# A change to a kernel

A Trainium2 kernel in raw Bass. Each change is traced through the code before it is run; then its result is given, and at the end why.

## The inputs

From the reference program:

~~~python
D_MODEL = 1024
BATCH = 1
SEQ = 512
DEPTH = 2
D_MIX = D_MODEL
CHUNK = 128
A_GROUPS = 4
A_WIDTH = D_MIX // 4
A_HEAD = A_WIDTH // A_GROUPS
B_GROUPS = 4
B_WIDTH = D_MIX // 4
CONV_W = 3
C_HEADS = 4
C_WIDTH = D_MIX // 2
C_HEAD = C_WIDTH // C_HEADS
ROPE_BASE = 10000.0
D_PROJ = 2 * A_WIDTH + 3 * B_WIDTH + 4 * C_WIDTH
D_FF = 2816
MACARON = 0.5
EPS = 1e-6
N_EVEN = (DEPTH + 1) // 2
N_ODD = DEPTH // 2
POOL_DIM = D_MODEL // 2
POOL_WINDOWS = (2, 4, 8, 16)
N_POOL_GROUPS = len(POOL_WINDOWS)
POOL_GROUP_DIM = POOL_DIM // N_POOL_GROUPS
MLA_HEADS = 8
QK_NOPE_DIM = 64
QK_ROPE_DIM = 32
QK_DIM = QK_NOPE_DIM + QK_ROPE_DIM
V_HEAD_DIM = 64
Q_LORA_RANK = 256
KV_LORA_RANK = 128
Q_BLOCK = 128
EVEN_IN_DIM = POOL_DIM + Q_LORA_RANK + KV_LORA_RANK + QK_ROPE_DIM
EVEN_MIX_DIM = POOL_DIM + MLA_HEADS * V_HEAD_DIM
LRU_WIDTH = D_MODEL
LRU_HEADS = 4
LRU_HEAD_DIM = LRU_WIDTH // LRU_HEADS
CONV_WIDTH = 4
LRU_C = 8.0
MEM_TOKENS = 256
MEM_HEADS = 4
RMS_EPS = 1e-6
def setup_inputs(seed=0):
    out = dict(first_inputs(seed))
    for name, value in second_inputs(seed + 1).items():
        if name != "x":
            out[name + "_2"] = value
    return out
def setup_inputs(seed=0):
    import zlib
    import numpy as np
    out = dict(_drawn_inputs(seed))
    spreads = {}
    factors = {'ev_norm_2': 4.138,
     'ev_pool_scale_2': 4.693,
     'ev_q_norm_2': 8.0,
     'ev_kv_norm_2': 8.0,
     'od_norm_2': 4.72,
     'od_b_rgate_2': 8.0,
     'od_b_igate_2': 8.0,
     'xa_norm_x_2': 8.0,
     'xa_norm_mem_2': 8.0,
     'ffn_norm_2': 3.138,
     'final_norm_2': 2.792}
    for name, (base, spread) in spreads.items():
        noise = np.random.default_rng([zlib.crc32(name.encode()), seed]).standard_normal(out[name].shape)
        drawn = base * np.exp(spread * noise) if base else spread * noise
        out[name] = __import__('jax').numpy.asarray(drawn.astype(out[name].dtype))
    for name, factor in factors.items():
        out[name] = (out[name] * factor).astype(out[name].dtype)
    return out
~~~

## The kernel

This version passes the check below. Parts that the changes do not touch are left out, as marked.

~~~python
from contextlib import ExitStack
import numpy as np
import concourse.bass as bass
from concourse import mybir
F32 = mybir.dt.float32
F32R = mybir.dt.float32r
I32 = mybir.dt.int32
ALU = mybir.AluOpType
ACT = mybir.ActivationFunctionType
AX = mybir.AxisListType
P = 128
SEQ = 512
D = 1024
KD = D // P
NB = SEQ // P
# ... lines 16 to 18 left out
EPS = 1e-6
UNIT = KD * P
SLOTS = 4
AHEAD = 2
MEM = 256
# ... lines 24 to 28 left out
NOPE = 64
ROPE = 32
QK = NOPE + ROPE
XH = 4
LRU_HEADS = 4
LRU_C = 8.0
F_STAGE = (0, 2, 3, 5, 8, 11)
# ... lines 36 to 40 left out
def column_plan():
    layer = {}
    at = 0
# ... lines 44 to 49 left out
    at = 0
    for name, n in (("first", 8), ("final1", 8), ("qn", 2), ("kvn", 1), ("pool", 4), ("od", 8),
                    ("cw", 32), ("cb", 8), ("br", 8), ("bi", 8), ("lam", 8), ("xax", 16), ("xam", 16),
                    ("ffn", 16), ("final2", 8), ("freq", 1), ("sign", 1)):
# ... lines 54 to 58 left out
def unit_order():
# ... lines 60 to 67 left out
    def memory(a):
        for h in range(XH):
            out.extend((kind, a, h, j) for kind in ("xq", "xk", "xv") for j in range(2))
        out.extend(("xo", a, m) for m in range(KD))
# ... lines 72 to 91 left out
SHARED = {
# ... lines 93 to 108 left out
    "start_vector": "zero blocks gains",
}
SEMAPHORE = {event: name for name, events in SHARED.items() for event in events.split()}
class Signals:
# ... lines 113 to 119 left out
    def tick(self, name, *event, by=1):
        of = SEMAPHORE.get(name, name)
        self.counts[of] = self.counts.get(of, 0) + by
        self.values[(name, *event)] = self.counts[of]
        return self.handle(of), by
    def at(self, name, *event):
        return self.handle(SEMAPHORE.get(name, name)), self.known[(name, *event)] if self.known else 1
class Memory:
    def __init__(self, nc, ctx):
# ... lines 129 to 132 left out
        self.gxh, self.gxl = sb("gxh", KD * SEQ, F32R), sb("gxl", KD * SEQ, F32R)
        self.raw = [sb(f"raw{r}", UNIT) for r in range(SLOTS)]
        self.whi = [sb(f"whi{r}", UNIT, F32R) for r in range(SLOTS)]
        self.wlo = [sb(f"wlo{r}", UNIT, F32R) for r in range(SLOTS)]
        self.R, self.acc = sb("R", SEQ), sb("acc", SEQ)
        self.sq, self.xs, self.sd = sb("sq", SEQ), sb("xs", SEQ), sb("sd", SEQ)
        self.ones, self.ident = sb("ones", P), sb("ident", P)
        self.lcols = [sb(f"lcol{l}", LCOL["all"]) for l in range(DEPTH)]
        self.rcol = sb("rcol", RCOL["all"])
# ... lines 142 to 147 stand in the diff
        self.m3 = self.mixer3_tiles()
    def sb(self, name, cols, dt=F32):
        return self.stack.enter_context(self.nc.sbuf_tensor(name, [P, cols], dt))
    def group(self, prefix, table):
        out = {}
        for name, cols, dt in table:
# ... lines 154 to 205 left out
    def rc(self, name, j=0, n=1):
        return self.rcol[:, RCOL[name] + j:RCOL[name] + j + n]
    def lc(self, l, name, j=0, n=1):
        return self.lcols[l][:, LCOL[name] + j:LCOL[name] + j + n]
def seq(t, k, n=SEQ):
    return t[:, k * n:(k + 1) * n]
def gain_after(M, i):
    if i == -1:
        return lambda m: M.rc("first", m)
    for l in range(DEPTH):
        if i == F_STAGE[2 * l]:
# ... lines 217 to 219 left out
        if i == F_STAGE[2 * l + 1]:
            return lambda m: M.lc(l, "next", m)
    name, at = {6: ("xax", 0), 7: ("ffn", 0), 8: ("od", 0), 9: ("xax", 8), 10: ("ffn", 8), 11: ("final2", 0)}[i]
    return lambda m: M.rc(name, at + m)
LENS = [SEQ - P * i for i in range(NB)]
OFFS = [sum(LENS[:i]) for i in range(NB)]
# ... lines 226 to 229 left out
def tensor_program(pe, S, M):
    bank = M.bank
    holds = {}
    ring = [0]
    def claim(b, *emptied):
        if b in holds:
            pe.wait_ge(*S.at(*holds[b]))
        holds[b] = emptied
        return bank[b]
    def next_bank(*emptied):
        ring[0] += 1
        return claim((ring[0] - 1) % 4, *emptied)
    def unit(key, out, pairs, first=True, last=True, arrive=None):
# ... lines 243 to 251 left out
        for k, (h, l) in enumerate(pairs):
            mm = pe.matmul(out, seq(lo, k, P), h, start=False, stop=last and k == len(pairs) - 1)
        mm.then_inc(*S.tick("used", u))
    gx = [(seq(M.gxh, k), seq(M.gxl, k)) for k in range(KD)]
# ... lines 256 to 261 left out
        return pe.matmul(out, lo[:, cols], h, start=False, stop=last)
    def open_unit(key):
        u = U[key]
        pe.wait_ge(*S.at("hi", u))
        pe.wait_ge(*S.at("lo", u))
        return u
    def total(emptied, of, n=SEQ):
# ... lines 269 to 276 stand in the diff
        per = len(keys) // KD
        for m in range(KD):
            b = next_bank("xs", i, m)
# ... lines 280 to 299 stand in the diff
        i, T = M1_STAGE[l], M.m1[l]
        for j in range(4):
            project(("m1", l, j), next_bank("ga", l, j)[:, :], i if j == 0 else None)
            if j == 0:
                norm(i)
                pe.wait_ge(*S.at("blocks"))
            if j == 2:
                for n in range(2):
                    b = claim(4 + n, "csq", l, n)
                    pe.wait_ge(*S.at("gelu", l, n))
                    pe.matmul(b[:, :], M.blocks[:, :], seq(T["vg"], n), start=True, stop=True).then_inc(
                        *S.tick("mean", l, n))
        for n in range(2):
            b = claim(4 + n, "vroot", l, n)
            pe.wait_ge(*S.at("csq", l, n))
            pe.matmul(b[:, :], M.blocks[:, :], seq(T["vtg"], n), start=True, stop=True).then_inc(*S.tick("var", l, n))
        def head_variance(h):
            b = claim(4, "hroot", l, h)
            pe.wait_ge(*S.at("rsq", l, h))
            pe.matmul(b[:, :], M.ones[:, :], T["rsq"][:, :], start=True, stop=True).then_inc(*S.tick("hvar", l, h))
        for h in range(C_HEADS):
# ... lines 321 to 325 left out
            b4 = claim(4, "vtok", l, h)
            pe.wait_ge(*S.at("vT", l, h))
            pe.wait_ge(*S.at("centring", l))
            for n in range(NB):
                mm = pe.matmul(seq(b4, n, P), seq(T["vT"], n, P), T["centring"][:, :], start=True, stop=True)
            mm.then_inc(*S.tick("vturn", l, h))
# ... lines 332 to 334 left out
            for n, (b, o) in enumerate(((5, 0), (6, 0), (7, 0), (7, 256))):
                if n < 3:
                    claim(b, "sm", l, h, min(n, 2) if n < 2 else 3)
                mm = pe.matmul(bank[b][:, o:o + LENS[n]], seq(T["kr"], n, P), T["qr"][:, n * P:SEQ], start=True, stop=True)
                if n != 2:
                    mm.then_inc(*S.tick("score1", l, h, n))
            b4 = claim(4, "ret", l, h)
            for n in range(NB):
                pe.wait_ge(*S.at("sm", l, h, n))
                mm = pe.matmul(b4[:, n * P:SEQ], seq(T["vtok"], n, P), T["sm"][:, OFFS[n]:OFFS[n] + LENS[n]],
                               start=n == 0, stop=n == NB - 1)
            mm.then_inc(*S.tick("inner", l, h))
        head_variance(C_HEADS - 1)
        for j in range(2):
            b = claim(6 + j, "vtg", l, j)
            pe.wait_ge(*S.at("vn", l, j))
            for n in range(NB):
                tr = pe.transpose(seq(b, n, P), T["vg"][:, j * SEQ + n * P:j * SEQ + (n + 1) * P], M.ident[:, :])
            tr.then_inc(*S.tick("gturn", l, j))
        pe.wait_ge(*S.at("ws", l))
        for j in range(2):
            b = claim(4 + j, "gbias", l, j)
            pe.wait_ge(*S.at("vtg", l, j))
            for k in range(2):
                for n in range(NB):
                    c = j * SEQ + n * P + k * 64
                    mm = pe.matmul(b[k * 64:k * 64 + 64, n * P:(n + 1) * P], T["vtg"][:, c:c + 64],
                                   seq(T["ws"], 2 * j + k, P), start=True, stop=True)
            mm.then_inc(*S.tick("gmix", l, j))
# ... lines 364 to 369 left out
    def mixer2():
        T = M.m2
        project(("m2", 0), next_bank("c", 2)[:, :], M2_STAGE)
        norm(M2_STAGE)
# ... lines 374 to 376 left out
        project(("m2", 4), claim(4, "ub", 0)[:, :])
        pe.wait_ge(*S.at("total", 2))
        total(("Rn", 0), seq(T["K"], 0)).then_inc(*S.tick("fsum"))
        project(("m2", 5), claim(5, "ub", 1)[:, :])
        project(("m2", 6), claim(6, "ub", 2)[:, :])
# ... lines 382 to 392 left out
        for n in range(NB):
# ... lines 394 to 398 left out
            mm = pe.matmul(b[:, :], T["cl2"][:, ts], M.whi[u % SLOTS][:, wide], start=False, stop=True)
            mm.then_inc(*S.tick("kv_up", MLA_HEADS + n) if n < NB - 1 else S.tick("used", u))
        u = open_unit(("poolw",))
        for j in range(4):
            b = next_bank("pool_lo", j)
            pe.wait_ge(*S.at("pooled", j))
            mm = product3(b[:, :], u, slice(j * P, (j + 1) * P), seq(T["yh"], j), seq(T["yl"], j), True, True)
        mm.then_inc(*S.tick("used", u))
        for j in (0, 1):
            pe.wait_ge(*S.at("latent", j))
        for half in range(2):
            u = open_unit(("qup", half))
            for e in range(4):
                b = next_bank(*(("rot_a", half), ("rot_b", half), ("qnope", half, 1), ("qnope", half, 3))[e])
                for k in range(2):
                    mm = product3(b[:, :], u, slice((2 * e + k) * P, (2 * e + k + 1) * P), T[f"ch{k}"][:, :],
                                  T[f"cl{k}"][:, :], k == 0, k == 1)
                mm.then_inc(*S.tick("q_up", half, e) if e < 3 else S.tick("used", u))
        b = claim(7, "off")
        pe.transpose(b[:, 0:P], M.causal[:, :], M.ident[:, :]).then_inc(*S.tick("turned_mask"))
# ... lines 419 to 436 left out
        def values(h):
# ... lines 438 to 440 left out
            for j in range(NB):
                pe.wait_ge(*S.at("pt2", h, j))
                mm = pe.matmul(b[0:64, j * P:SEQ], seq(T[f"Vs{n}"], j, NOPE),
                               T[f"pt{n}"][:, COL_AT[j]:COL_AT[j] + SEQ - j * P], start=j == 0, stop=j == NB - 1)
            mm.then_inc(*S.tick("pv2", h))
# ... lines 446 to 455 left out
    def memory(a):
        i, T = XA_STAGE[a], M.xa[a]
        norm(i)
        mp = [(seq(T["mh"], k, MEM), seq(T["ml"], k, MEM)) for k in range(KD)]
        def head_tiles(h):
# ... lines 461 to 465 left out
            if h % 2 == 0:
                pe.wait_ge(*S.at("macc", a))
                total(("mroot", a, h), M.acc[:, 0:MEM], MEM).then_inc(*S.tick("msum", a, h))
# ... lines 469 to 472 left out
            b = claim(6, "Vh", a, h)
            for j in range(2):
                pe.wait_ge(*S.at("VT", a, h, j))
            for s in range(2):
                for j in range(2):
                    tr = pe.transpose(seq(b, 2 * s + j, P), T["VT"][:, j * MEM + s * P:j * MEM + (s + 1) * P],
                                      M.ident[:, :])
            tr.then_inc(*S.tick("xvturn", a, h))
        def scores(h):
# ... lines 482 to 484 left out
            for n in range(NB):
                b = claim(4 + n // 2, "exp3", a, h, n + 1) if n % 2 == 0 else b
                for j in range(2):
                    mm = pe.matmul(seq(b, n % 2, MEM), T["Qh"][:, j * SEQ + n * P:j * SEQ + (n + 1) * P],
                                   seq(T["Kh"], j, MEM), start=j == 0, stop=j == 1)
                if n % 2:
                    mm.then_inc(*S.tick("score3", a, h, n // 2))
        def values(h):
            for n in range(NB):
                pe.wait_ge(*S.at("pn3", a, h, n))
            for s in range(2):
                b = claim(6 + s, "pt3", a, h, s)
                for n in range(NB):
                    tr = pe.transpose(seq(b, n, P), T[f"pr{h % 2}"][:, n * MEM + s * P:n * MEM + (s + 1) * P],
                                      M.ident[:, :])
                tr.then_inc(*S.tick("turn3", a, h, s))
            for j in range(2):
# ... lines 502 to 505 left out
                for s in range(2):
                    mm = pe.matmul(b[:, :], T[f"Vh{h % 2}"][:, s * MEM + j * P:s * MEM + (j + 1) * P], seq(T["pt"], s),
                                   start=s == 0, stop=s == 1)
                mm.then_inc(*S.tick("pv3", a, h, j))
# ... lines 510 to 516 left out
        residual(i, [("xo", a, m) for m in range(KD)], [(seq(T["yh"], k), seq(T["yl"], k)) for k in ALL_Y],
                 [("y3", a, k) for k in ALL_Y])
    def mixer3():
        T = M.m3
        def gate_products(h):
# ... lines 522 to 524 left out
            for o in range(4):
                b = claim(4 + o, "sig", h, o)
                for k in range(2):
                    mm = product3(b[:, :], u, slice((2 * o + k) * P, (2 * o + k + 1) * P), seq(T[f"xh{n}"], k),
                                  seq(T[f"xl{n}"], k), k == 0, k == 1)
            mm.then_inc(*S.tick("used", u))
        norm(M3_STAGE)
        for h in (0, 2):
            for e in range(2):
                for j in range(2):
                    project(("m3x", h + e, j), next_bank("xp", h + e, j)[:, :],
                            M3_STAGE if (h, e, j) == (0, 0, 0) else None)
            for e in range(2):
                gate_products(h + e)
                for j in range(2):
# ... lines 540 to 546 stand in the diff
        ffn(2 * l)
        mixer1(l)
        ffn(2 * l + 1)
    mixer2()
    memory(0)
    ffn(4)
# ... lines 553 to 559 stand in the diff
        if u >= NU:
            return
        r = u % SLOTS
        act.wait_ge(*S.at(f"loaded{r}", u))
        if u >= SLOTS:
            act.wait_ge(*S.at("used", u - SLOTS))
        act.activation(M.whi[r][:, :], M.raw[r][:, :], ACT.Copy).then_inc(*S.tick("hi", u))
    def ahead(key):
# ... lines 568 to 574 stand in the diff
        for m in range(KD):
            for j in range(per):
                ahead(keys[m * per + j])
            act.wait_ge(*S.at("xs", i, m))
            act.wait_ge(*S.at("acc", i, m - 1))
            act.activation(M.sq[:, :], M.xs[:, :], ACT.Square).then_inc(*S.tick("sq", i, m))
    def fresh():
        act.wait_ge(*S.at("rcol"))
        for m in range(KD):
# ... lines 584 to 592 stand in the diff
            ahead(("gate", f, m))
            if m == 0:
                root(i)
            ahead(("up", f, m))
            act.wait_ge(*S.at("a", f, m))
            if m:
# ... lines 599 to 601 left out
    def mixer1(l):
        i, T = M1_STAGE[l], M.m1[l]
        act.wait_ge(*S.at("gx", i - 1, KD - 1))
        for t, src in ((T["ct"], T_in["cos"]), (T["sn"], T_in["sin"]), (T["dk"], T_in["decay"]),
                       (T["ws"], T_in["ws"][l]), (T["bs"], T_in["bs"][l])):
            act.dma_start(t[:, :], src).then_inc(*S.tick("tables", l, by=16))
        for j in range(4):
            ahead(("m1", l, j))
            if j == 0:
                root(i)
# ... lines 612 to 614 left out
            if j == 2:
                for n in range(2):
                    act.wait_ge(*S.at("centred", l, n))
                    act.activation(seq(T["vtg"], n), seq(T["vg"], n), ACT.Square).then_inc(*S.tick("csq", l, n))
        for n in range(2):
            act.wait_ge(*S.at("var", l, n))
            act.activation((T["kr"], T["qr"])[n][:, :], bank[4 + n][:, :], ACT.Sqrt, bias=EPS, scale=1.0 / 64).then_inc(
                *S.tick("vroot", l, n))
        def head_root(h):
# ... lines 624 to 626 left out
            act.activation(T["inv"][:, :], bank[4][:, :], ACT.Sqrt, bias=EPS, scale=1.0 / P).then_inc(
                *S.tick("hroot", l, h))
        for h in range(C_HEADS):
# ... lines 630 to 637 left out
            act.activation(T["vtok"][:, :], bank[4][:, :], ACT.Copy).then_inc(*S.tick("vtok", l, h))
# ... lines 639 to 646 left out
            act.activation(T["rsq"][:, :], T["ret"][:, :], ACT.Square).then_inc(*S.tick("rsq", l, h))
        head_root(C_HEADS - 1)
        for j in range(2):
            act.wait_ge(*S.at("gturn", l, j))
            act.activation(seq(T["vtg"], j), bank[6 + j][:, :], ACT.Copy).then_inc(*S.tick("vtg", l, j))
# ... lines 652 to 654 left out
    def mixer2():
        T = M.m2
        act.wait_ge(*S.at("gx", M2_STAGE - 1, KD - 1))
        act.dma_start(T["pos"][:, :], T_in["pos"]).then_inc(*S.tick("pos2", by=16))
        act.dma_start(T["inv"][:, :], T_in["invcnt"]).then_inc(*S.tick("pos2", by=16))
# ... lines 660 to 663 left out
        root(M2_STAGE)
        ahead(("m2", 1))
        ahead(("m2", 2))
        for j in range(KD):
            act.activation(seq(T["K"], j), seq(M.x, j), ACT.Square, scale=M.rc("final1", j)).then_inc(*S.tick("fsq", j))
# ... lines 669 to 671 left out
        act.activation(M.sq[:, :], M.sq[:, :], ACT.Sqrt, bias=EPS, scale=1.0 / D).then_inc(*S.tick("Rn_root"))
# ... lines 673 to 675 left out
        act.activation(T["ub0"][:, 0:SEQ], seq(T["Q"], 6), ACT.Square).then_inc(*S.tick("csq2", 2))
# ... lines 677 to 682 left out
        for j in range(2):
            act.wait_ge(*S.at("c", j))
            act.activation(T[f"ub{1 + j}"][:, 0:SEQ], seq(T["Q"], 4 + j), ACT.Square).then_inc(*S.tick("csq2", j))
        act.wait_ge(*S.at("kvsum"))
        act.wait_ge(*S.at("rstd", M2_STAGE))
        act.activation(M.sd[:, :], bank[7][:, :], ACT.Sqrt, bias=EPS, scale=1.0 / P).then_inc(*S.tick("kvroot"))
        act.wait_ge(*S.at("qsum"))
        act.wait_ge(*S.at("kv_rstd"))
        act.activation(M.sd[:, :], bank[7][:, :], ACT.Sqrt, bias=EPS, scale=0.5 / P).then_inc(*S.tick("qroot"))
# ... lines 692 to 699 left out
        for h in range(MLA_HEADS):
            act.wait_ge(*S.at("kv_up", h))
            act.activation(T["K"][0:64, h * SEQ:(h + 1) * SEQ], bank[h_bank(h)][0:64, :], ACT.Copy).then_inc(
                *S.tick("knope", h))
        for n in range(NB):
            act.wait_ge(*S.at("kv_up", MLA_HEADS + n) if n < NB - 1 else S.at("used", U[("kvup",)]))
            act.activation(seq(T["V"], n), bank[4 + n % 2][:, :], ACT.Copy).then_inc(*S.tick("V", n))
        ahead(("poolw",))
        act.wait_ge(*S.at("used", U[("poolw",)]))
        for j in range(4):
            act.activation(seq(T["yh"], j), bank[p_bank(j)][:, :], ACT.Copy, scale=M.rc("pool", j)).then_inc(
# ... lines 711 to 728 left out
        scale = QK ** -0.5
        def exponentials(h):
# ... lines 731 to 734 left out
            for i in range(NB):
                act.activation(T[f"pr{n}"][:, ROW_AT[i]:ROW_AT[i] + WIDE[i]], bank[i][:, 0:WIDE[i]], ACT.Exp,
                               bias=T[f"mx{n}"][:, i:i + 1], scale=scale, accum_out=T[f"sums{n}"][:, i:i + 1]).then_inc(
# ... lines 738 to 752 left out
    def memory(a):
# ... lines 754 to 756 left out
        act.dma_start(T["mem"][:, :].rearrange("p (k t) -> p k t", k=KD),
                      T_in["memT"].rearrange("(k p) t -> p k t", p=P)).then_inc(*S.tick("mem", a, by=16))
        scale = (D // XH) ** -0.5
        def head_tiles(h):
            for j in range(2):
                ahead(("xq", a, h, j))
            if h % 2 == 0:
                act.wait_ge(*S.at("msum", a, h))
                act.wait_ge(*S.at("m_rstd", a, h - 2) if h else S.at("rstd", i))
                act.activation(M.sd[:, 0:MEM], bank[7][:, 0:MEM], ACT.Sqrt, bias=EPS, scale=1.0 / D).then_inc(
# ... lines 767 to 773 left out
            act.activation(T[f"Vh{h % 2}"][:, :], bank[6][:, :], ACT.Copy).then_inc(*S.tick("Vh", a, h))
        def exponentials(h):
# ... lines 776 to 778 left out
            for s in range(2):
                act.wait_ge(*S.at("mx3", a, h, s))
                for e in range(2):
                    m = 2 * s + e
                    act.activation(seq(T[f"pr{n}"], m, MEM), seq(bank[4 + s], e, MEM), ACT.Exp,
                                   bias=T[f"mx{n}"][:, m:m + 1], scale=scale,
                                   accum_out=T[f"sums{n}"][:, m:m + 1]).then_inc(*S.tick("exp3", a, h, m))
        def turned(h):
            if h:
                act.wait_ge(*S.at("pv3", a, h - 1, 1))
            for s in range(2):
                act.wait_ge(*S.at("turn3", a, h, s))
                act.activation(seq(T["pt"], s), bank[6 + s][:, :], ACT.Copy).then_inc(*S.tick("pt3", a, h, s))
# ... lines 792 to 798 left out
        residual(i, [("xo", a, m) for m in range(KD)])
    def mixer3():
        T = M.m3
        root(M3_STAGE)
        act.wait_ge(*S.at("gx", M3_STAGE - 1, KD - 1))
        act.dma_start(T["pos"][:, :], T_in["pos"]).then_inc(*S.tick("pos3", by=16))
        act.wait_ge(*S.at("lam", "ready"))
        act.activation(T["lt"][:, 0:8], T["lt"][:, 0:8], ACT.Exp, scale=-1.0).then_inc(*S.tick("lam_exp"))
# ... lines 807 to 811 left out
        def recurrence(h):
# ... lines 813 to 817 left out
            for j in range(2):
                act.activation(seq(T["rr"], j), bank[4 + j][:, :], ACT.Sigmoid,
                               bias=T["hc"][:, 2 * n + j:2 * n + j + 1]).then_inc(*S.tick("sig", h, j))
            for j in range(2):
                act.activation(seq(T["ii"], j), bank[6 + j][:, :], ACT.Sigmoid,
                               bias=T["hc"][:, 4 + 2 * n + j:5 + 2 * n + j]).then_inc(*S.tick("sig", h, 2 + j))
# ... lines 824 to 828 left out
            for j in range(2):
                act.activation(seq(T["aa"], j), seq(T["rr"], j), ACT.Exp, scale=-1.0).then_inc(*S.tick("decayed", h, j))
            for j in range(2):
                act.wait_ge(*S.at("decayed", h, j))
                act.activation(seq(T["rr"], j), seq(T["aa"], j), ACT.Square).then_inc(*S.tick("a2", h, j))
            for j in range(2):
                act.wait_ge(*S.at("w", h, j))
                act.activation(seq(T["uu"], j), seq(T["uu"], j), ACT.Sqrt).then_inc(*S.tick("mult", h, j))
# ... lines 837 to 854 left out
            ahead(("m3w", h + 1))
            ahead(("m3g", h + 1, 0))
            ahead(("m3g", h + 1, 1))
            recurrence(h + 1)
        residual(M3_STAGE, [("o3", m) for m in range(KD)])
    for m in range(0, KD, 2):
# ... lines 861 to 868 stand in the diff
        mixer1(l)
        ffn(2 * l + 1)
    mixer2()
    memory(0)
    ffn(4)
# ... lines 874 to 884 stand in the diff
    def next(self):
        self.n += 1
        return (self.n - 1) % 4
    def many(self, n):
        return [self.next() for _ in range(n)]
def bank_plan():
# ... lines 891 to 894 left out
    def residual(i):
        for m in range(KD):
            out["xs", i, m] = ring.next()
    for l in range(DEPTH):
        ffn(2 * l)
        residual(F_STAGE[2 * l])
# ... lines 901 to 908 left out
        residual(F_STAGE[2 * l + 1])
# ... lines 910 to 920 left out
    for a in range(2):
        if a:
            ffn(4)
            residual(F_STAGE[4])
# ... lines 925 to 938 left out
    residual(F_STAGE[5])
# ... lines 940 to 947 left out
def vector_program(dve, S, M):
    bank = M.bank
    def at_bank(*key):
        return bank[BANK[key]]
    def rstd(i):
        dve.wait_ge(*S.at("root", i))
        dve.reciprocal(M.R[:, :], M.sd[:, :]).then_inc(*S.tick("rstd", i))
    def used(*key):
        return S.at("used", U[key])
    def residual(i, last, scale):
        gain = gain_after(M, i)
        dve.wait_ge(*S.at("sum", i))
        dve.memset(M.acc[:, :], 0.0).then_inc(*S.tick("acc", i, -1))
        for m in range(KD):
            dve.wait_ge(*used(*last(m)))
            dve.wait_ge(*S.at("acc", i, m - 1))
            if i == M2_STAGE:
                dve.wait_ge(*S.at("x_scaled", m))
            elif i:
                dve.wait_ge(*S.at("x", i - 1, m))
            else:
                dve.wait_ge(*S.at(f"x_tile{m}"))
# ... lines 970 to 977 stand in the diff
            dve.wait_ge(*S.at("sq", i, m))
            dve.tensor_tensor(M.acc[:, :], M.acc[:, :], M.sq[:, :], ALU.add).then_inc(*S.tick("acc", i, m))
    def fresh():
        dve.wait_ge(*S.at("rcol"))
        for m in range(KD):
# ... lines 983 to 988 stand in the diff
            if m == 0:
                rstd(i)
                dve.wait_ge(*S.at("rstd", i))
            dve.wait_ge(*used("gate", f, m))
            if m:
                dve.wait_ge(*S.at("silu", f, m - 1))
            dve.tensor_tensor(T["a"][:, :], at_bank("a", f, m)[:, :], M.R[:, :], ALU.mult).then_inc(*S.tick("a", f, m))
# ... lines 996 to 998 left out
            dve.tensor_tensor(T["u"][:, :], at_bank("u", f, m)[:, :], M.R[:, :], ALU.mult).then_inc(*S.tick("u", f, m))
# ... lines 1000 to 1008 left out
    def mixer1(l):
# ... lines 1010 to 1015 left out
        dve.wait_ge(*S.at("fill", "ones"))
        dve.wait_ge(*S.at("masks", "ident"))
        dve.wait_ge(*S.at("masks", "causal"))
        dve.scalar_tensor_tensor(T["centring"][:, :], M.ones[:, :], -1.0 / P, M.ident[:, :], ALU.mult, ALU.add).then_inc(
            *S.tick("centring", l))
        dve.memset(T["z"][:, 0:2], 0.0).then_inc(*S.tick("z0", l))
        for j in range(4):
            if j == 0:
                rstd(i)
                dve.wait_ge(*S.at("rstd", i))
# ... lines 1026 to 1028 left out
            dve.tensor_tensor(T["ga"][:, :], at_bank("ga", l, j)[:, :], M.R[:, :], ALU.mult).then_inc(*S.tick("ga", l, j))
# ... lines 1030 to 1034 left out
            if j == 1:
                dve.tensor_tensor(T["ct"][:, :], T["ct"][:, :], M.R[:, :], ALU.mult).then_inc(*S.tick("rot_table", l))
                dve.tensor_tensor(T["sn"][:, :], T["sn"][:, :], M.R[:, :], ALU.mult).then_inc(*S.tick("rot_table", l))
            if j == 2:
                for n in range(2):
                    dve.wait_ge(*S.at("mean", l, n))
                    dve.scalar_tensor_tensor(seq(T["vg"], n), bank[4 + n][:, :], -1.0 / 64, seq(T["vg"], n), ALU.mult,
                                             ALU.add).then_inc(*S.tick("centred", l, n))
        for n in range(2):
            t = (T["kr"], T["qr"])[n]
            dve.wait_ge(*S.at("vroot", l, n))
            dve.reciprocal(t[:, :], t[:, :]).then_inc(*S.tick("vinv", l, n))
# ... lines 1047 to 1050 left out
        def finish_head(h):
            tile = 4 + h
            dve.wait_ge(*S.at("hroot", l, h))
            dve.reciprocal(T["inv"][:, :], T["inv"][:, :]).then_inc(*S.tick("hinv", l, h))
# ... lines 1055 to 1060 left out
        def rotate(h, e, out):
# ... lines 1062 to 1072 left out
            dve.tensor_tensor(out[:, :], out[:, :], T["t1"][:, :], ALU.add).then_inc(*S.tick("rope", l, h, e))
        dve.wait_ge(*S.at("rot_table", l))
        for h in range(C_HEADS):
# ... lines 1076 to 1078 left out
            dve.tensor_tensor(T["vT"][:, :], at_bank("vT", l, h)[:, :], M.R[:, :], ALU.mult).then_inc(*S.tick("vT", l, h))
# ... lines 1080 to 1088 left out
            dve.tensor_tensor(T["ga"][:, :], at_bank("gg", l, h)[:, :], M.R[:, :], ALU.mult).then_inc(*S.tick("gg", l, h))
# ... lines 1090 to 1100 left out
            dve.tensor_scalar(T["ret"][:, :], bank[4][:, :], 1.0, None, ALU.mult).then_inc(*S.tick("ret", l, h))
        for j in range(2):
            dve.wait_ge(*S.at("gmix", l, j))
            bias = seq(T["bs"], j, P)[:, None, :].to_broadcast([P, NB, P])
# ... lines 1105 to 1107 left out
            dve.tensor_tensor(T["ga"][:, :].rearrange("p (n t) -> p n t", n=NB),
                              bank[4 + j][:, :].rearrange("p (n t) -> p n t", n=NB), bias, ALU.add).then_inc(
# ... lines 1110 to 1116 left out
        for j in range(2):
# ... lines 1118 to 1121 left out
            dve.tensor_tensor(cg[:, :], at_bank("cg", l, j)[:, :], M.R[:, :], ALU.mult).then_inc(*S.tick("cg", l, j))
            dve.wait_ge(*S.at("cg", l, j))
            dve.tensor_tensor(cg[:, :], cg[:, :], M.R[:, :], ALU.mult).then_inc(*S.tick("cg2", l, j))
# ... lines 1125 to 1129 left out
            for n in (1, 2):
                dve.wait_ge(*S.at("cv", l, j, n - 1))
                dve.scalar_tensor_tensor(cg[:, :], z[:, n:n + SEQ], M.lc(l, "conv", 2 * n + j), cg[:, :], ALU.mult,
                                         ALU.add).then_inc(*S.tick("cv", l, j, n))
            dve.wait_ge(*S.at("cv", l, j, 2))
            dve.tensor_tensor(cg[:, :], cg[:, :], M.R[:, :], ALU.mult).then_inc(*S.tick("cvR", l, j))
# ... lines 1136 to 1141 left out
    def mixer2():
# ... lines 1143 to 1152 left out
        dve.tensor_scalar(angle, angle, M.rc("freq"), None, ALU.mult).then_inc(*S.tick("angle", 1))
        dve.wait_ge(*S.at("angle", 1))
        dve.tensor_scalar(whole, angle, 1.0 / TWO_PI, 12582912.0, ALU.mult, ALU.add).then_inc(*S.tick("angle", 2))
        dve.wait_ge(*S.at("angle", 2))
        dve.tensor_scalar(whole, whole, -12582912.0, None, ALU.add).then_inc(*S.tick("angle", 3))
        for n, part in enumerate((p1, p2, p3)):
            dve.wait_ge(*S.at("angle", 3 + n))
            dve.scalar_tensor_tensor(angle, whole, -part, angle, ALU.mult, ALU.add).then_inc(*S.tick("angle", 4 + n))
# ... lines 1161 to 1272 left out
        yf, scale = tmp, QK ** -0.5
# ... lines 1274 to 1340 left out
    def memory(a):
        i, T = XA_STAGE[a], M.xa[a]
        scale = (D // XH) ** -0.5
# ... lines 1344 to 1349 left out
        sq = T["pr0"]
# ... lines 1351 to 1387 left out
        def soften(h):
# ... lines 1389 to 1398 left out
            dve.reciprocal(T[f"sums{n}"][:, :], T[f"sums{n}"][:, :]).then_inc(*S.tick("recip3", a, h))
# ... lines 1400 to 1425 left out
    def mixer3():
# ... lines 1427 to 1435 left out
        dve.tensor_scalar(w, e, 2.0, None, ALU.add).then_inc(*S.tick("lam", 2))
        dve.wait_ge(*S.at("lam", 2))
        dve.reciprocal(w, w).then_inc(*S.tick("lam", 3))
# ... lines 1439 to 1444 left out
        for n in (15, 13, 11, 9, 7, 5, 3):
            dve.wait_ge(*S.at("series", n + 2, 1))
            dve.tensor_scalar(hc[:, :], hc[:, :], 1.0 / n, None, ALU.add).then_inc(*S.tick("series", n, 0))
# ... lines 1448 to 1450 left out
        dve.tensor_scalar(hc[:, :], hc[:, :], 1.0, None, ALU.add).then_inc(*S.tick("lam", 6))
# ... lines 1452 to 1454 left out
        dve.scalar_tensor_tensor(sp8[:, :], w, 2.0, sp8[:, :], ALU.mult, ALU.add).then_inc(*S.tick("lam", 8))
# ... lines 1456 to 1463 left out
        def x_tile(h, j):
            xp, c = T[f"xp{j}"], seq(T[f"xc{h % 2}"], j)
            dve.wait_ge(*used("m3x", h, j))
            dve.wait_ge(*S.at("rstd", M3_STAGE))
            dve.tensor_tensor(xp[:, 4:], at_bank("xp", h, j)[:, :], M.R[:, :], ALU.mult).then_inc(*S.tick("xp", h, j))
# ... lines 1469 to 1472 left out
            dve.tensor_scalar(c, xp[:, 1:1 + SEQ], col("cw", 0), col("cb", 0), ALU.mult, ALU.add).then_inc(
                *S.tick("cv3_first", h, j))
            dve.wait_ge(*S.at("cv3_first", h, j))
            for k in range(3):
                if k:
                    dve.wait_ge(*S.at("cv3", h, j, k - 1))
                dve.scalar_tensor_tensor(c, xp[:, 2 + k:2 + k + SEQ], col("cw", 8 * (k + 1)), c, ALU.mult,
                                         ALU.add).then_inc(*S.tick("cv3", h, j, k))
# ... lines 1481 to 1485 left out
        def recurrence(h):
            n = h % 2
            for j in range(2):
# ... lines 1489 to 1491 left out
                dve.scalar_tensor_tensor(seq(T["rr"], j), seq(T["rr"], j), sp8[:, h * 2 + j:h * 2 + j + 1], cut[:, :],
                                         ALU.mult, ALU.add).then_inc(*S.tick("la", h, j))
# ... lines 1494 to 1497 left out
            for j in range(2):
                dve.wait_ge(*S.at("a2", h, j))
                dve.scalar_tensor_tensor(seq(T["uu"], j), seq(T["rr"], j), 1.0, seq(T["uu"], j), ALU.add,
# ... lines 1501 to 1504 left out
            for j in range(2):
# ... lines 1506 to 1508 left out
                dve.tensor_tensor(seq(T["ga"], j), at_bank("m3ga", h, j)[:, :], M.R[:, :], ALU.mult).then_inc(
# ... lines 1510 to 1515 left out
            for j in range(2):
                dve.wait_ge(*S.at("drive", h, j))
                dve.wait_ge(*S.at("decayed", h, j))
                dve.tensor_tensor_scan(seq(T["t"], j), seq(T["aa"], j), seq(T["uu"], j), 0.0, ALU.mult,
                                       ALU.add).then_inc(*S.tick("scan", h, j))
# ... lines 1521 to 1533 left out
        for h in (0, 2):
            if h:
                dve.wait_ge(*S.at("sig", h - 1, 3))
            for n, name in enumerate(("br", "bi")):
                dve.wait_ge(*S.at("lam", 7))
                dve.tensor_scalar(hc[:, 4 * n:4 * n + 4], M.rc(name, 2 * h, 4), 1.0, None, ALU.mult).then_inc(
# ... lines 1540 to 1551 left out
    dve.memset(M.sd[:, 0:64], 0.0).then_inc(*S.tick("zero"))
    dve.wait_ge(*S.at("zero"))
    dve.wait_ge(*S.at("fill", "blocks"))
    dve.tensor_copy(M.blocks[0:64, 64:P], M.sd[0:64, 0:64]).then_inc(*S.tick("blocks"))
    dve.tensor_copy(M.blocks[64:P, 0:64], M.sd[64:P, 0:64]).then_inc(*S.tick("blocks"))
    fresh()
# ... lines 1558 to 1563 left out
        ffn(2 * l)
        mixer1(l)
        ffn(2 * l + 1)
    mixer2()
    memory(0)
    ffn(4)
# ... lines 1570 to 1581 stand in the diff
    pool.memset(M.ident[:, :], 0.0).then_inc(*S.tick("fill", "ident"))
    pool.wait_ge(*S.at("fill", "ident"))
    pool.affine_select(out=M.ident[:, :], in_=M.ident[:, :], compare_op=ALU.not_equal, fill=1.0, base=0,
                       pattern=[[-1, P]], channel_multiplier=1).then_inc(*S.tick("masks", "ident"))
    pool.affine_select(out=M.causal[:, :], in_=M.causal[:, :], compare_op=ALU.is_ge, fill=0.0, base=0,
                       pattern=[[1, P]], channel_multiplier=-1).then_inc(*S.tick("masks", "causal"))
# ... lines 1588 to 1592 left out
def sync_program(sp, S, M, T_in):
    sp.dma_start(M.rcol[:, :], T_in["rcols"]).then_inc(*S.tick("rcol", by=16))
    for m in range(1, KD, 2):
        sp.dma_start(seq(M.x, m), T_in["xT"][m * P:(m + 1) * P, :]).then_inc(*S.tick(f"x_tile{m}", by=16))
    for u in range(NU):
        r = u % SLOTS
# ... lines 1599 to 1604 stand in the diff
        sync_program(nc.sync, S, M, T_in)
        pool_program(nc.gpsimd, S, M)
        tensor_program(nc.tensor, S, M)
        scalar_program(nc.scalar, S, M, T_in)
        vector_program(nc.vector, S, M)
        return S.values
# ... lines 1611 to 1617 left out
def stream(i):
# ... lines 1619 to 1622 left out
    for l in range(DEPTH):
# ... lines 1624 to 1630 left out
        wo = i["w_out"][l].reshape(KD, P, D)[list(Y_ORDER)].reshape(D, D)
# ... lines 1632 to 1636 left out
    kr = np.concatenate([np.zeros((D, 64), np.float32), kr, swap], 1)
# ... lines 1638 to 1685 left out
def kernel(**inputs):
# ... lines 1687 to 1690 left out
    lcols = np.stack([np.concatenate([columns(v) for v in (
        i["ffn1_norm"][l], i["mix_norm"][l], i["ffn2_norm"][l],
        *((i["ffn1_norm"][l + 1], np.ones(D, np.float32)) if l + 1 < DEPTH else (i["final_norm"], i["ev_norm_2"][0])),
# ... lines 1694 to 1708 left out
    def program(known):
        nc = bacc.Bacc("TRN2", target_bir_lowering=False, num_devices=1)
        T_in = {k: nc.dram_tensor(k, a.shape, mybir.dt.from_np(a.dtype), kind="ExternalInput").ap()
                for k, a in arrays.items()}
        T_in["outT"] = nc.dram_tensor("outT", (D, SEQ), F32, kind="ExternalOutput").ap()
# ... lines 1714 to 1718 left out
~~~

## The check

Each version is built for the chip and then run in the instruction-level simulator with its race detector on. The run must end, and the outputs must be finite and agree with the reference within bounds. A version can fail by a data race, a semaphore race, a deadlock, NaN or inf, wrong values, a read of memory that it has not written, or a refusal by the build. The simulator fills memory that was never written with NaN and refuses most reads of bytes that still belong to an earlier tile.

## Change 1, to the kernel above

~~~diff
--- before.py
+++ after.py
@@ -142,6 +142,7 @@
         self.blocks, self.causal = sb("blocks", P), sb("causal", P)
         self.bank = [ctx.enter_context(nc.psum_tensor(f"bank{n}", [P, 512], F32)) for n in range(8)]
         self.f = [self.ffn_tiles(f) for f in range(6)]
+        self.squares = [self.acc, self.sq, self.xs, self.sd, self.R, self.f[0]["a"], self.f[0]["s"], self.f[0]["u"]]
         self.m1 = [self.mixer1_tiles(l) for l in range(DEPTH)]
         self.m2 = self.mixer2_tiles()
         self.xa = [self.memory_tiles(a) for a in range(2)]
@@ -269,8 +270,6 @@
         b = claim(7, *emptied)
         return pe.matmul(b[:, 0:n], M.ones[:, :], of, start=True, stop=True)
     def norm(i):
-        if i == 0:
-            return
         pe.wait_ge(*S.at("acc", i - 1, KD - 1))
         total(("root", i), M.acc[:, :]).then_inc(*S.tick("sum", i))
     def residual(i, keys, pairs, arrive):
@@ -280,20 +279,26 @@
             for j in range(per):
                 part = slice(j * KD, min((j + 1) * KD, len(pairs)))
                 unit(keys[m * per + j], b[:, :], pairs[part], j == 0, j == per - 1, arrive[part] if m == 0 else None)
-    def fresh():
-        pe.wait_ge(*S.at("fill", "ones"))
-        b = claim(7, "root", 0)
-        for m in range(KD):
-            pe.wait_ge(*S.at("sq", -1, m))
-            mm = pe.matmul(b[:, :], M.ones[:, :], (M.sq, M.xs)[m % 2][:, :], start=m == 0, stop=m == KD - 1)
-            mm.then_inc(*S.tick("fresh_sum", m) if m < KD - 1 else S.tick("sum", 0))
+    def last_norm():
+        b = claim(7, "root", 12)
+        pe.wait_ge(*S.at("acc", 11, KD - 2))
+        pe.wait_ge(*S.at("sq", 11, KD - 1))
+        for n in range(NB):
+            pe.matmul(b[:, n:n + 1], seq(M.acc, n, P), M.ones[:, 0:1], start=True, stop=False)
+            mm = pe.matmul(b[:, n:n + 1], seq(M.sq, n, P), M.ones[:, 0:1], start=False, stop=True)
+        mm.then_inc(*S.tick("sum", 12))
+        b = claim(6, "xo")
+        pe.wait_ge(*S.at("spread"))
+        pe.matmul(b[:, :], M.ones[:, :], M.R[:, :], start=True, stop=True).then_inc(*S.tick("last_rstd"))
     def ffn(f):
         i, T = F_STAGE[f], M.f[f]
         for m in range(KF):
             project(("gate", f, m), next_bank("a", f, m)[:, :], i if m == 0 else None)
-            if m == 0:
+            if m == 0 and f:
                 norm(i)
             project(("up", f, m), next_bank("u", f, m)[:, :])
+            if m == 0 and not f:
+                norm(i)
         residual(i, [("down", f, m, j) for m in range(KD) for j in range(3)],
                  [(seq(T["hh"], k), seq(T["hl"], k)) for k in range(KF)], [("hidden", f, k) for k in range(KF)])
     def mixer1(l):
@@ -540,7 +545,7 @@
                     project(("m3g", h + e, j), next_bank("m3ga", h + e, j)[:, :])
         residual(M3_STAGE, [("o3", m) for m in range(KD)], [(seq(T["yh"], k), seq(T["yl"], k)) for k in ALL_Y],
                  [("y4", k) for k in ALL_Y])
-    fresh()
+    pe.wait_ge(*S.at("fill", "ones"))
     pe.wait_ge(*S.at("masks", "ident"))
     pe.wait_ge(*S.at("masks", "causal"))
     for l in range(DEPTH):
@@ -553,7 +558,7 @@
     mixer3()
     memory(1)
     ffn(5)
-    norm(12)
+    last_norm()
 def scalar_program(act, S, M, T_in):
     bank = M.bank
     def split_hi(u):
@@ -568,7 +573,7 @@
         split_hi(U[key] + AHEAD)
     def root(i):
         act.wait_ge(*S.at("sum", i))
-        act.wait_ge(*(S.at("rstd", i - 1) if i else S.at("blocks")))
+        act.wait_ge(*(S.at("rstd", i - 1) if i else S.at("acc", -1, KD - 1)))
         act.activation(M.sd[:, :], bank[7][:, :], ACT.Sqrt, bias=EPS, scale=1.0 / D).then_inc(*S.tick("root", i))
     def residual(i, keys):
         per = len(keys) // KD
@@ -584,9 +589,13 @@
             act.wait_ge(*S.at(f"x_tile{m}"))
             act.activation(seq(M.gxh, m), seq(M.x, m), ACT.Copy, scale=M.rc("first", m)).then_inc(
                 *S.tick("gxh_act", m))
-            if m > 1:
-                act.wait_ge(*S.at("fresh_sum", m - 2))
-            act.activation((M.sq, M.xs)[m % 2][:, :], seq(M.x, m), ACT.Square).then_inc(*S.tick("sq", -1, m))
+            if m == KD // 2:
+                split_hi(0)
+        split_hi(1)
+        for m in range(KD):
+            if m == 0:
+                act.wait_ge(*S.at("blocks"))
+            act.activation(M.squares[m][:, :], seq(M.x, m), ACT.Square).then_inc(*S.tick("sq", -1, m))
     def ffn(f):
         i, T = F_STAGE[f], M.f[f]
         for m in range(KF):
@@ -861,8 +870,6 @@
         act.dma_start(seq(M.x, m), T_in["xT"][m * P:(m + 1) * P, :]).then_inc(*S.tick(f"x_tile{m}", by=16))
     for l in range(DEPTH):
         act.dma_start(M.lcols[l][:, :], T_in["lcols"][l]).then_inc(*S.tick("lcols", by=16))
-    for u in range(AHEAD):
-        split_hi(u)
     fresh()
     for l in range(DEPTH):
         ffn(2 * l)
@@ -874,11 +881,13 @@
     mixer3()
     memory(1)
     ffn(5)
-    root(12)
-    act.wait_ge(*S.at("xo"))
-    act.dma_start(T_in["outT"].rearrange("(k p) t -> p k t", p=P),
-                  M.x[:, :].rearrange("p (k t) -> p k t", k=KD)).then_inc(*S.tick("out", by=16))
-    act.wait_ge(*S.at("out"))
+    act.wait_ge(*S.at("sum", 12))
+    act.wait_ge(*S.at("rstd", 11))
+    act.activation(M.sd[:, 0:NB], bank[7][:, 0:NB], ACT.Sqrt, bias=EPS, scale=1.0 / D).then_inc(*S.tick("root", 12))
+    for m in range(0, KD, 2):
+        act.wait_ge(*S.at("xo", m))
+        act.dma_start(T_in["outT"][m * P:(m + 1) * P, :], seq(M.x, m)).then_inc(*S.tick("out_act", by=16))
+    act.wait_ge(*S.at("out_act"))
 class Ring:
     def __init__(self):
         self.n = 0
@@ -970,8 +979,14 @@
             dve.scalar_tensor_tensor(M.xs[:, :], at_bank("xs", i, m)[:, :], scale, seq(M.x, m), ALU.mult,
                                      ALU.add).then_inc(*S.tick("xs", i, m))
             dve.wait_ge(*S.at("xs", i, m))
-            dve.tensor_scalar(seq(M.gxh, m), M.xs[:, :], gain(m), None, ALU.mult).then_inc(*S.tick("gxh", i, m))
+            if i < F_STAGE[5]:
+                dve.tensor_scalar(seq(M.gxh, m), M.xs[:, :], gain(m), None, ALU.mult).then_inc(*S.tick("gxh", i, m))
             dve.tensor_scalar(seq(M.x, m), M.xs[:, :], 1.0, None, ALU.mult).then_inc(*S.tick("x", i, m))
+            if i == F_STAGE[5]:
+                if m < KD - 1:
+                    dve.wait_ge(*S.at("sq", i, m))
+                    dve.tensor_tensor(M.acc[:, :], M.acc[:, :], M.sq[:, :], ALU.add).then_inc(*S.tick("acc", i, m))
+                continue
             dve.wait_ge(*S.at("gxh", i, m))
             dve.scalar_tensor_tensor(seq(M.gxl, m), M.xs[:, :], gain(m), seq(M.gxh, m).bitcast(F32), ALU.mult,
                                      ALU.subtract).then_inc(*S.tick("gx", i, m))
@@ -983,6 +998,12 @@
             dve.wait_ge(*S.at("gxh_act", m))
             dve.scalar_tensor_tensor(seq(M.gxl, m), seq(M.x, m), M.rc("first", m), seq(M.gxh, m).bitcast(F32), ALU.mult,
                                      ALU.subtract).then_inc(*S.tick("gx", -1, m))
+        for m in range(1, KD):
+            dve.wait_ge(*S.at("sq", -1, m))
+            if m > 1:
+                dve.wait_ge(*S.at("acc", -1, m - 1))
+            dve.tensor_tensor(M.acc[:, :], M.acc[:, :], M.squares[m][:, :],
+                              ALU.add).then_inc(*S.tick("acc", -1, m))
     def ffn(f):
         i, T = F_STAGE[f], M.f[f]
         for m in range(KF):
@@ -1570,12 +1591,17 @@
     mixer3()
     memory(1)
     ffn(5)
-    rstd(12)
+    dve.wait_ge(*S.at("root", 12))
+    dve.reciprocal(M.sd[:, NB:2 * NB], M.sd[:, 0:NB]).then_inc(*S.tick("rstd", 12))
     dve.wait_ge(*S.at("rstd", 12))
+    dve.wait_ge(*S.at("x", 11, KD - 1))
+    for n in range(NB):
+        dve.tensor_scalar(seq(M.R, n, P), M.ident[:, :], M.sd[:, NB + n:NB + n + 1], None, ALU.mult).then_inc(
+            *S.tick("spread"))
+    dve.wait_ge(*S.at("last_rstd"))
     for m in range(KD):
-        dve.wait_ge(*S.at("x", 11, m))
-        dve.scalar_tensor_tensor(seq(M.x, m), seq(M.x, m), M.rc("final2", m), M.R[:, :], ALU.mult, ALU.mult).then_inc(
-            *S.tick("xo"))
+        dve.scalar_tensor_tensor(seq(M.x, m), seq(M.x, m), M.rc("final2", m), bank[6][:, :], ALU.mult,
+                                 ALU.mult).then_inc(*S.tick("xo", m))
 def pool_program(pool, S, M):
     for name, t in (("ones", M.ones), ("blocks", M.blocks), ("causal", M.causal)):
         pool.memset(t[:, :], 1.0).then_inc(*S.tick("fill", name))
@@ -1599,6 +1625,10 @@
         if u >= SLOTS:
             sp.wait_ge(*S.at("lo", u - SLOTS))
         sp.dma_start(M.raw[r][:, :], T_in["stream"][u]).then_inc(*S.tick(f"loaded{r}", u, by=16))
+    for m in range(1, KD, 2):
+        sp.wait_ge(*S.at("xo", m))
+        sp.dma_start(T_in["outT"][m * P:(m + 1) * P, :], seq(M.x, m)).then_inc(*S.tick("out_sp", by=16))
+    sp.wait_ge(*S.at("out_sp"))
 def build(nc, T_in, known):
     with ExitStack() as ctx:
         S, M = Signals(nc, ctx, known), Memory(nc, ctx)
~~~

### Trace

1. The hunks, in order.
 - Memory: `self.squares` names eight existing tiles (acc, sq, xs, sd, R and f[0]'s a, s, u).
 - TensorE: `norm(0)` is no longer skipped. `fresh` is replaced by `last_norm` (banks 7 and 6; "sum" 12, "last_rstd"). In ffn 0 the norm follows the first up unit, and the "fill","ones" wait moves to the top.
 - ScalarE: `root(0)` waits on acc(-1,7), the Squares form a second loop over `M.squares`, and splits 0 and 1 sit inside `fresh`. The tail takes a [P,4] root and four output DMAs.
 - VectorE: stage 11 skips gxh/gxl and its last acc add. `fresh` sums the squares into acc. The tail builds diagonal blocks in R and scales x from bank 6.
 - Sync: four output DMAs on "out_sp".

2. Who writes the eight squares first, and does anything else still use those bytes? ScalarE writes `M.squares[m]` from `seq(M.x, m)`, and its first loop has already waited on every `x_tile{m}`. sd is the delicate one: VectorE zeroes `M.sd[:, 0:64]` and copies it into blocks. At m=0 ScalarE waits on "blocks", whose final value covers both copies, so the m=3 write of sd comes after their reads. VectorE does those copies before its own `fresh()` and needs only the pool fill for them, so no cycle arises. The tables for a, s and u are left out. Each is used as `T["a"][:, :]` against a 512-wide bank, which fits the shape.

3. The VectorE sum. For m=1 it waits on sq(-1,1), yet it also reads acc, which sq(-1,0) wrote. Is that covered? Both increments are on "sq" from ScalarE, with values 1 and 2, and the Trainium skill's TensorE page calls the ScalarE queue strict FIFO. Since each increment fires on completion, value 2 needs both instructions complete. For m=2 the waits are sq(-1,2) and acc(-1,1). For m=7 they are sq(-1,7) and acc(-1,6). acc(-1,m) exists for m=1..7, so `norm(0)`'s acc(-1,7) is a defined key, distinct from the later memset key acc(0,-1).

4. Can ffn 0 lock up? TensorE runs gate(0,0), then up(0,0), then the norm. Those units are 0 and 1 if the stream follows the order of use; the unit table is left out, but AHEAD = 2 presumes that order. Split 0 comes after m=4 of ScalarE's first loop and split 1 after that loop, so both are issued before any wait on the sum. ScalarE then runs `ahead(gate)` (split 2) and `root(0)`, which waits on sum 0. That needs acc(-1,7), which VectorE produces from squares already issued. VectorE's gx(-1,m) needs only gxh_act. No engine waits on a later one.

5. Reuse of the borrowed tiles after the sum. `root(0)` writes sd after acc(-1,7), so the read of squares[3] is over. VectorE's reciprocal into R follows root 0, which follows sum 0 and hence acc(-1,7). a is written after rstd 0, and ScalarE's s depends on a. Residual 0 waits on "sum", 0 before its `memset(M.acc)`, so the TensorE read of acc is over. xs is rewritten later still. ScalarE's new sq write waits on xs(0,0) and acc(0,-1). Each reuse hangs on an explicit wait.

6. Stage 11. F_STAGE[5] = 11, so gxh and gx are not produced. Does anything wait on them? Printed gx waits use `M1_STAGE[l] - 1`, `M2_STAGE - 1`, `M3_STAGE - 1` or a projection's stage, and no projection follows stage 11. For m=0: xs, x, wait on sq, acc(11,0). Mid-trip m=4 starts by waiting on acc(11,3), which means sq(11,3) has finished reading xs, so the xs overwrite is ordered against ScalarE. At m=7 ScalarE waits on acc(11,6), which exists, and writes sq(11,7). VectorE skips the add, leaving squares 0..6 in acc and the eighth in sq.

7. `last_norm`. `claim(7, "root", 12)` waits on the preceding holder. ffn 5's `norm(11)` left root 11 there, a real event. It then waits on acc(11,6) and sq(11,7), matching step 6. For n=0 the first matmul gives acc[:, 0:128].T @ ones[:,0:1] into column 0, and the second adds the sq part. Does the next start=True at n=1 damage column 0? The Trainium skill's PSUM page says the flag clears written bits of the bank in those quadrants, not data, and group 0 is already finished. At n=3 the result is four complete columns, one token per partition. Operands are fp32 in SBUF, and the output is [128,1] fp32 in one bank.

8. ScalarE root 12 waits on sum 12 and rstd 11, then writes sd[:, 0:4]. VectorE reads that into sd[:, 4:8] after root 12, and waits on rstd 12 before using the columns as pointer scalars. All bytes read there are freshly written.

9. R as diagonal blocks: R[k, n*128+j] = ident[k,j] * rstd(token n*128+k). The "spread" event reaches 4 and its key holds that final count. TensorE waits on it, and ones.T @ R gives rstd[t] on every partition. Earlier readers of R in printed lines are VectorE instructions, and VectorE's own waits on rstd 12 and x(11,7) come before it writes the blocks. Is bank 6 free? `claim` waits on the release event of the last holder. Bank 6's printed users in memory(1), Vh and pt3, tick for every head; what line 502–505 claims is left out. The event `("xo",)` given to the new claim would be looked up only by another claim of bank 6, and none follows.

10. The final scaling takes x in SBUF, final2 as a pointer scalar and bank 6, so one PSUM tensor input, which VectorE allows. x(11,7) was waited on, covering all x writes. The former separate multiply by R is replaced by the same value, so the arithmetic agrees.

11. Output. xo(m) takes values 1..8. ScalarE sends m=0,2,4,6 and sync m=1,3,5,7, each after its own xo. Both waits at the end use the final count, 4 × 16 = 64, on separate semaphores, so the shared-semaphore hazard of partial DMA counts does not bite. DMA rows m*128.. cover all 1024 rows once.

12. New semaphore names: spread, last_rstd, out_act, out_sp; fresh_sum and out go. `handle` is left out, so whether the total stays within the limit cannot be formed. The growth is two at most.

13. Removed waits: "fill","ones" is now at the top of TensorE; "blocks" is in ScalarE's `fresh`; fresh_sum guarded tiles that are no longer alternated. The riskiest new access is the Square into sd over bytes used for blocks, closed by `act.wait_ge(*S.at("blocks"))`. Next is the four-start bank 7, closed by finishing each column before the next start. No fault was found on the printed lines, so a pass is forecast.

Verdict before the run: it passes the check (chance of passing: 86 in 100).

### Result

The version passed the check. It also gave the right result on a Trainium2 chip.

## Why change 1 passed

A near version failed with a data race:

~~~text
RaceCondition: Single-core race (core 0)
WRITE(acc) without proper synchronization with prior op WRITE(acc) which is Activation instruction #20, but this WRITE is only synchronized with Activation instructions through #18.
Prior Instruction I-19322 : ACT Activation out=[dt.float32@acc_set:[[512, 128], [1, 512]]] in=[dt.float32@x_set+1536:[[4096, 128], [1, 512]], 0, 1, 0] func=ActivationFunctionType.Square  update:S[sq]++1
Current Instruction I-22449 : DVE TensorTensor wait:S[sq]>=2 out=[dt.float32@acc_set:[[512, 128], [1, 512]]] in=[dt.float32@sq_set:[[512, 128], [1, 512]], dt.float32@xs_set:[[512, 128], [1, 512]]] op=AluOpType.add  update:S[acc]++1
~~~

From that version to this one:

~~~diff
--- before.py
+++ after.py
@@ -143,5 +143,5 @@
         self.bank = [ctx.enter_context(nc.psum_tensor(f"bank{n}", [P, 512], F32)) for n in range(8)]
         self.f = [self.ffn_tiles(f) for f in range(6)]
-        self.squares = [self.sq, self.xs, self.sd, self.acc, self.R, self.f[0]["a"], self.f[0]["s"], self.f[0]["u"]]
+        self.squares = [self.acc, self.sq, self.xs, self.sd, self.R, self.f[0]["a"], self.f[0]["s"], self.f[0]["u"]]
         self.m1 = [self.mixer1_tiles(l) for l in range(DEPTH)]
         self.m2 = self.mixer2_tiles()
@@ -1003,5 +1003,5 @@
             if m > 1:
                 dve.wait_ge(*S.at("acc", -1, m - 1))
-            dve.tensor_tensor(M.acc[:, :], (M.acc if m > 1 else M.squares[0])[:, :], M.squares[m][:, :],
+            dve.tensor_tensor(M.acc[:, :], M.acc[:, :], M.squares[m][:, :],
                               ALU.add).then_inc(*S.tick("acc", -1, m))
     def ffn(f):
~~~

The change is most easily broken where ScalarE still fills the borrowed tiles while VectorE already accumulates into `M.acc`. At m=1 VectorE waits only on `S.at("sq", -1, m)`, value 2, then reads and writes acc. Squares m=2 to 7 may still be running.

The order of `self.squares` keeps this right: `self.acc` is entry 0. ScalarE's only write of acc in that loop is its first Square. Value 2 cannot arrive before that Square has completed, because the Trainium skill's TensorE page makes ScalarE strict FIFO and increments fire at completion. The running sum then touches acc on VectorE alone, each add waiting on the one before.

The near version listed acc as entry 3 and let the first add form sq plus xs into acc. The message shows this: the add with `wait:S[sq]>=2` is ordered through Activation #18, the m=1 Square, while #20, the m=3 Square, also writes acc. Nothing ordered those two writes. Moving acc to entry 0 and adding in place removes the later ScalarE write.

The rule, an ordered pair of writes to one buffer, is the checker's, stated in the message. The chip gave the right result for this version; no chip result is shown for the near version.

The trace in hindsight. The forecast was right. Step 3 decided it: value 2 covers both Squares, so acc is complete before the first add.

Step 2: "needs only the pool fill" is false; the copies also wait on `S.at("zero")`. Its "Each is used" is unsupported for s: of the three, the printed ffn lines use only `T["a"]` and `T["u"]`. Step 4: "needs only gxh_act" is false; VectorE's `fresh` first waits on `S.at("rcol")`. Step 10: "former separate multiply by R" is false; R was already an operand of the same `scalar_tensor_tensor`.

Step 12's "two at most" rests on the left-out sharing table: four names come and two go, so the bound holds only if both removed ones had a semaphore of their own. Step 9's bank 6 and step 6's unprinted gx waits also rested on left-out lines; the pass settles both for the simulator.

To carry over. When an accumulator also serves as one of several scratch tiles that another engine fills in order, check that its fill comes no later than the fill covered by the first add's wait.
